# A change to a kernel

A Trainium2 kernel in Tile. Each change is traced through the code before it is run; then its result is given, and at the end why.

## The inputs

From the reference program:

~~~python
D_MODEL = 2048
BATCH = 1
SEQ = 256
DEPTH = 1
D_MIX = D_MODEL
SSD_WIDTH = D_MIX // 2
ATT_WIDTH = D_MIX - SSD_WIDTH
SSD_HEAD_DIM = 64
SSD_HEADS = SSD_WIDTH // SSD_HEAD_DIM
SSD_GROUPS = 2
SSD_STATE = 128
SSD_CHUNK = 128
CONV_WIDTH = 4
CONV_CH = SSD_WIDTH + 2 * SSD_GROUPS * SSD_STATE
ATT_HEAD_DIM = 64
ATT_HEADS = ATT_WIDTH // ATT_HEAD_DIM
ATT_KV_HEADS = 4
ATT_GROUP = ATT_HEADS // ATT_KV_HEADS
KV_WIDTH = ATT_KV_HEADS * ATT_HEAD_DIM
CMP_BLOCK = 32
CMP_STRIDE = 16
CMP_HIDDEN = 256
SEL_BLOCK = 64
N_SELECT = 16
WINDOW = 512
Q_BLOCK = 128
N_BRANCH = 3
ROPE_THETA = 500000.0
ROPE_DIM = ATT_HEAD_DIM // 4
D_FF = -((-8 * D_MODEL) // (3 * 256)) * 256
NORM_EPS = 1e-6
NEG_INF = -1e30
FORCE_SCORE = 1e4
IN_WIDTHS = (SSD_WIDTH, CONV_CH, SSD_HEADS, ATT_WIDTH, KV_WIDTH, KV_WIDTH, KV_WIDTH, KV_WIDTH, KV_WIDTH, KV_WIDTH, ATT_HEADS * N_BRANCH)
D_IN = sum(IN_WIDTHS)
D_MIX_2 = D_MODEL
D_FOX = D_MIX_2 // 2
D_HGRN = D_MIX_2 - D_FOX
FOX_HEADS = 8
def setup_inputs(seed=0):
    out = dict(first_inputs(seed))
    for name, value in second_inputs(seed + 1).items():
        if name != "x":
            out[name + "_2"] = value
    return out
def setup_inputs(seed=0):
    import zlib
    import numpy as np
    out = dict(_drawn_inputs(seed))
    spreads = {}
    factors = {'conv_b': 2.723,
     'cmp_pe_k': 8.0,
     'g_mix_pre_2': 2.698,
     'g_hgrn_out_2': 34.892,
     'g_mix_post_2': 32.732,
     'g_ffn_pre_2': 41.439,
     'conv_b_2': 40.329,
     'g_ffn_post_2': 187.303,
     'g_ple_in_2': 189.705,
     'g_ple_post_2': 200.0}
    for name, (base, spread) in spreads.items():
        noise = np.random.default_rng([zlib.crc32(name.encode()), seed]).standard_normal(out[name].shape)
        drawn = base * np.exp(spread * noise) if base else spread * noise
        out[name] = jnp.asarray(drawn.astype(out[name].dtype))
    for name, factor in factors.items():
        out[name] = (out[name] * factor).astype(out[name].dtype)
    return out
~~~

## The kernel

This version passes the check below. Parts that the changes do not touch are left out, as marked.

~~~python
from contextlib import ExitStack
import numpy as np
import concourse.bass as bass
import concourse.tile as tile
from concourse import mybir
F32 = mybir.dt.float32
F32R = mybir.dt.float32r
U32 = mybir.dt.uint32
AF = mybir.ActivationFunctionType
OP = mybir.AluOpType
AX = mybir.AxisListType
T = 256
D = 2048
KD = D // 128
FF = 5632
NF = FF // 128
EPS = 1e-6
NEG = -1e30
HEADS = 16
# ... lines 20 to 27 stand in the diff
def _columns(table, spec):
    at = 0
    for name, n in spec:
        table[name] = (at, at + n)
        at += n
    return at
N_PAR = _columns(PAR, [
# ... lines 35 to 41 stand in the diff
    ("ident", 128), ("tri", 128), ("ones", 128), ("after", 128), ("cos", 16), ("sin", 16),
    ("causal", 256), ("cmp_bias", 30), ("cmp_keep", 30), ("diag8", 8), ("hg", 768),
])
def constants():
    c = np.zeros((128, N_CST), np.float32)
    def put(name, a):
        lo, hi = CST[name]
        c[:len(a), lo:hi] = np.asarray(a, np.float32).reshape(len(a), hi - lo)
    i = np.arange(128)
    put("ident", np.eye(128))
# ... lines 52 to 71 left out
    put("hg", hg)
    return c
class Net:
    def __init__(self, ctx, tc, a, out):
        self.tc, self.nc, self.a, self.out = tc, tc.nc, a, out
        self.fix = ctx.enter_context(tc.tile_pool(name="fix", bufs=1))
# ... lines 78 to 86 stand in the diff
        return (eng or self.nc.vector).tensor_tensor(out, x, y, op=op)
    def stt(self, out, x, s, y, op0, op1, **kw):
        return self.nc.vector.scalar_tensor_tensor(out, x, s, y, op0=op0, op1=op1, **kw)
    def ts(self, out, x, s1, s2, op0, op1=None, eng=None):
        kw = {} if op1 is None else {"op1": op1}
        return (eng or self.nc.vector).tensor_scalar(out, x, s1, s2, op0=op0, **kw)
    def mm(self, out, l, r, start=True, stop=True):
        return self.nc.tensor.matmul(out, l, r, start=start, stop=stop, skip_group_check=True)
    def slot(self, shape, name, dt=F32, tag="keep"):
        return self.big.tile(shape, dt, name=name, tag=tag, bufs=SLOTS[tag][0])
    def small(self, shape, name):
        return self.wk.tile(shape, F32, name=name, tag="m1", bufs=6)
    def bank(self, shape, name="m", tag="a"):
        return self.mp.tile(shape, F32, name=name, tag=tag, bufs=BANKS[tag])
    def reserve(self, t):
# ... lines 102 to 108 stand in the diff
    def cst(self, name, rows=128):
        lo, hi = CST[name]
        return self.cst_t[:rows, lo:hi]
    def operand(self, n, name, tag="keep"):
        per = SLOTS[tag][1] // 2
        tiles = [self.slot([128, per, 2, T], f"{name}{i}", F32R, tag) for i in range(-(-n // per))]
        return [tiles[k // per][:, k % per] for k in range(n)]
    def hidden(self, name):
        return self.operand(28, name) + self.operand(16, name + "w", "work")
    def split(self, xs, k, x, gain=None):
        t = xs[k]
        if gain is None:
            self.act(t[:, 0], x)
            self.tt(t[:, 1], x, t[:, 0].bitcast(F32), OP.subtract)
        else:
            self.act(t[:, 0], x, scale=gain)
            self.stt(t[:, 1], x, gain, t[:, 0].bitcast(F32), OP.mult, OP.subtract)
    def weights(self, src, n):
        nc = self.nc
        raw = self.ring.tile([128, RING], F32, name="raw", tag="raw", bufs=4)
        hi = self.ring.tile([128, RING], F32R, name="hi", tag="hi")
        lo = self.ring.tile([128, RING], F32R, name="lo", tag="lo")
# ... lines 131 to 137 left out
    def lin_b(self, src, ft, ks, xs, step):
        ps = self.st.tile([128, 2, T], F32, name="psb", tag="st")
        k0, last = ks[0], ks[-1]
        for at in range(k0, last + 1, step):
            n = min(step, last + 1 - at)
            with self.urgent():
                hi, lo = self.weights(src[ft, :, at:at + n, :], n * 128)
# ... lines 145 to 150 left out
    def lead_b(self, src, n, xs, feed=None):
        ps = [self.st.tile([128, 2, T], F32, name=f"psl{f}", tag="st") for f in range(n)]
        for at in range(0, KD, 2):
            if feed:
                feed(at)
            with self.urgent():
                hi, lo = self.weights(src[:n, :, at:at + 2, :].rearrange("f p k c -> p f (k c)"), n * 256)
# ... lines 158 to 164 left out
    def joined(self, ps):
        c = self.wk.tile([128, T], F32, name="jc", tag="jc")
        self.act(c, ps[:, 1])
        m = self.wk.tile([128, T], F32, name="jm", tag="jm")
        self.tt(m, ps[:, 0], c, OP.add)
        return m
    def lin_a(self, src, c, w, xs, step, ps=None):
        if ps is None:
            ps = [self.st.tile([128, 512], F32, name=f"psa{i}", tag="st") for i in range(2)]
        for at in range(0, len(xs), step):
# ... lines 175 to 185 stand in the diff
                    self.mm(p, xh, l, start=False, stop=False)
                    self.mm(p, xl, h, start=False, stop=k == len(xs) - 1)
        return ps
    def scaled(self, out, ps, r):
        self.turn ^= 1
        if self.turn:
            self.act(out, ps, scale=r)
        else:
            self.ts(out, ps, r, None, OP.mult)
    def chunk(self, src, c, w, xs, step, r, dst):
        ps = self.lin_a(src, c, w, xs, step)
        lo, hi = c * w, (c + 1) * w
        with self.urgent():
            for b, e, t, at in dst:
                x, y = max(lo, b), min(hi, e)
                if x < y:
                    for i in range(2):
                        self.scaled(t[:, i, at + x - b:at + y - b], ps[i][:, x - lo:y - lo], r[:, i:i + 1])
    def sum_squares(self, acc, k, x, scale=1.0):
        if k == 0:
            self.act(acc, x, AF.Square, scale=scale)
        else:
            sq = self.wk.tile([128, T], F32, name="sq", tag="sq", bufs=2)
            self.act(sq, x, AF.Square, scale=scale)
# ... lines 210 to 216 stand in the diff
        if n > 16:
            self.act(r, m, AF.Ln)
            self.act(r, r, AF.Exp, scale=-0.5)
        else:
            self.tt(r, m, self.mhalf[:, :n], OP.pow, self.nc.gpsimd)
        self.tt(q, r, r, OP.mult)
        self.stt(q, q, -0.5, m, OP.mult, OP.mult)
        self.stt(r, q, 1.5, r, OP.add, OP.mult)
        return r
    def across(self, acc, name, tag):
        p = self.bank([128, T], name, tag) if tag else self.st.tile([128, T], F32, name=name, tag="st")
        self.mm(p, self.cst("ones"), acc)
# ... lines 229 to 236 stand in the diff
            self.mm(p[:, i:i + 1], rb[:1, i * 128:(i + 1) * 128], self.cst("ones", 1)[:, :1])
        r = self.fix.tile([128, 2], F32, name=name, tag="rcol", bufs=2)
        self.nc.vector.tensor_copy(r, p)
        return r
    def flip(self, out, x):
        self.nc.tensor.transpose(out, x, self.cst("ident")[:x.shape[0], :x.shape[0]])
    def moved(self, out, ps):
        self.turn ^= 1
        if self.turn:
            self.act(out, ps)
        else:
            self.nc.vector.tensor_copy(out, ps)
    def load(self):
        nc = self.nc
        self.par_t = self.fix.tile([128, N_PAR], F32, name="par")
        self.cst_t = self.fix.tile([128, N_CST], F32, name="cst")
        self.h = self.fix.tile([128, KD, T], F32, name="h")
        self.mhalf = self.fix.tile([128, 16], F32, name="mhalf")
        nc.vector.memset(self.mhalf, -0.5)
        with self.urgent():
            nc.sync.dma_start(self.par_t[:, :16], self.a["par"][:, :16])
    def first_operand(self):
        self.acc = self.fix.tile([128, T], F32, name="acc0", tag="acc", bufs=2)
        self.xs = self.operand(KD, "xs", "operand")
        def feed(k):
            nc = self.nc
# ... lines 263 to 270 stand in the diff
        return feed
    def feature_tile(self, out, src, ft, xs, rb):
        ps = self.lin_b(src, ft, range(KD), xs, 8)
        with self.urgent():
            self.tt(out, self.joined(ps), rb, OP.mult)
    def cmp_columns(self):
        self.kc = self.slot([128, 4, T], "kc")
        for ft in range(4):
            self.feature_tile(self.kc[:, ft], self.a["w_cmp"], ft, self.xs, self.rb)
# ... lines 280 to 291 stand in the diff
        nc, a = self.nc, self.a
        g = []
        for v in range(2):
            pe = self.par("pe_v" if v else "pe_k").rearrange("p (a k) -> p a k", a=2)
            g0 = self.slot([128, 2, 2, 16, 16], f"g0{v}", tag="work")
            nc.gpsimd.memset(g0[:, :, :, N_CMP:], 0.0)
            for f in range(2):
                src = self.kc[:, 2 * v + f]
                for par in range(2):
# ... lines 301 to 311 left out
        for at in range(0, 16, 4):
# ... lines 313 to 335 left out
    def cmp_tables(self):
        nc = self.nc
        hid, w2 = self.compressed()
        p = self.bank([128, 4, 16], "kcmp")
        for k in range(2):
            self.mm(p.rearrange("p g i -> p (g i)"), w2[:, 0, k].rearrange("p a d -> p (a d)"), hid[:, k, :64],
                    start=k == 0, stop=k == 1)
        self.kb = self.fix.tile([128, 4, 2, 15], F32, name="kb")
        nc.gpsimd.memset(self.kb, 0.0)
        for s in range(2):
            nc.vector.tensor_copy(self.kb[s * 64:(s + 1) * 64, :, s], p[s * 64:(s + 1) * 64, :, :N_CMP])
        self.vb = []
        hv = hid[:, :, 64:].rearrange("p k (g i) -> p k g i", g=4)
        for half in range(2):
            p = self.bank([120, 64], "vcmp")
            hh = self.small([128, 2, 2, 4, 15], "hh")
            for k in range(2):
                nc.vector.tensor_copy(hh[:, k], hv[:, k, 2 * half:2 * half + 2, None, :N_CMP].to_broadcast([128, 2, 4, 15]))
            for k in range(2):
                self.mm(p, hh[:, k].rearrange("p g j i -> p (g j i)"), w2[:, 1, k, 0], start=k == 0, stop=k == 1)
            v = self.small([120, 64], "vc")
            nc.vector.tensor_copy(v, p)
            vb = self.misc[:120, 512 * half:512 * half + 512].rearrange("p (h d) -> p h d", h=8)
            self.tt(vb, v[:, None, :].to_broadcast([120, 8, 64]),
                    self.cst("diag8", 120)[:, :, None].to_broadcast([120, 8, 64]), OP.mult)
            self.vb.append(vb)
# ... lines 362 to 368 left out
    def rope(self, dst, src, n, tag):
        c = self.cst("cos").rearrange("p (a d) -> p a d", a=2)[:, :, None, :].to_broadcast([128, 2, n, 8])
        s = self.cst("sin").rearrange("p (a d) -> p a d", a=2)[:, :, None, :].to_broadcast([128, 2, n, 8])
        t = [self.small([128, 2, 16, 8], f"rp{i}")[:, :, :n] for i in range(4)]
        x1, x2 = src[:, :, :, 0:8], src[:, :, :, 8:16]
        self.tt(t[0], x1, c, OP.mult)
        self.tt(t[1], x2, s, OP.mult)
        self.tt(t[2], x2, c, OP.mult)
        self.tt(t[3], x1, s, OP.mult)
        for d in dst:
            self.tt(d[:, :, :, 0:8], t[0], t[1], OP.subtract)
            self.tt(d[:, :, :, 8:16], t[2], t[3], OP.add)
    def flipped_pairs(self, src, name):
        out = self.slot([128, 8, T], name)
        for j in range(0, 8, 2):
            p = self.bank([128, 2, 2, 128], "fl", "b")
            for q in range(2):
                for i in range(2):
# ... lines 387 to 408 stand in the diff
        for i in range(2):
            p = self.bank([128, 16, 15], "cs")
            for j in range(8):
                self.mm(p[:, 2 * j:2 * j + 2], qu[:, j, i * 128:(i + 1) * 128], self.kb[:, j // 2])
            s = self.small([128, 16, 15], "cmps")
            mx = self.small([128, 16], "cmpm")
            bias = self.cst("cmp_bias").rearrange("p (a i) -> p a i", a=2)[:, i, None, :].to_broadcast([128, 16, 15])
            keep = self.cst("cmp_keep").rearrange("p (a i) -> p a i", a=2)[:, i, None, :].to_broadcast([128, 16, 15])
            self.tt(s, p, bias, OP.add)
            nc.vector.tensor_reduce(mx, s, axis=AX.X, op=OP.max)
            self.tt(s, s, mx[:, :, None].to_broadcast([128, 16, 15]), OP.subtract)
            self.act(s, s, AF.Exp, scale=0.125)
            nc.vector.tensor_reduce(mx, s, axis=AX.X, op=OP.add)
            nc.vector.reciprocal(mx, mx)
            self.tt(mx, mx, self.gate[:, i, :, 0], OP.mult)
            self.tt(s, s, keep, OP.mult)
            self.tt(s, s, mx[:, :, None].to_broadcast([128, 16, 15]), OP.mult)
            pt = self.bank([120, 2, 128], "cpt", "b")
            for half in range(2):
                self.flip(pt[:, half], s[:, 8 * half:8 * half + 8].rearrange("p h i -> p (h i)"))
            t = self.misc[:120, 1024 + 256 * i:1280 + 256 * i].rearrange("p (a t) -> p a t", a=2)
            self.moved(t, pt)
            self.pc.append(t)
# ... lines 432 to 435 left out
    def nsa_group(self, g, i, ma):
# ... lines 437 to 442 left out
        for q in range(2):
            scores = self.slot([128, 2, 2, T], "ns", tag="work")
            st = self.small([128, 2, 2, 2], "nst")
            for j in range(2):
# ... lines 447 to 450 left out
                for r in range(2):
                    x, lo, s = scores[:, j, r, :n], st[:, 0, j, r:r + 1], st[:, 1, j, r:r + 1]
# ... lines 453 to 479 left out
    def to_operand(self, xs, k0, src, gain=None):
        for j in range(0, 8, 2):
            p = self.bank([128, 2, 2, 128], "fl", "b")
            for q in range(2):
                for i in range(2):
                    self.flip(p[:, q, i], src[:, i, (j + q) * 128:(j + q + 1) * 128])
            for q in range(2):
                x = p[:, q].rearrange("p a b -> p (a b)")
                self.split(xs, k0 + j + q, x, None if gain is None else gain[:, j + q:j + q + 1])
    def ssd_columns(self):
        a = self.a
        cw = self.par("conv_w").rearrange("p (f j) -> p f j", j=4)
        cb = self.par("conv_b")
        self.xc = self.slot([128, 8, T], "xc")
        self.bc = self.slot([128, 4, T], "bc", tag="work")
        feed = self.first_operand()
        lead = self.lead_b(a["w_xbc"], 3, self.xs, feed)
        for ft in range(12):
# ... lines 498 to 508 stand in the diff
            with self.urgent():
                self.act(y, u, AF.Identity, scale=cw[:, ft, 3:4], bias=cb[:, ft:ft + 1])
                for s in range(1, 4):
                    self.stt(y[:, s:], u[:, :T - s], cw[:, ft, 3 - s:4 - s], y[:, s:], OP.mult, OP.add)
            if ft % 4 == 3:
# ... lines 514 to 523 stand in the diff
        def row(name):
            return self.par(name)[:, None, :].to_broadcast(n)
        x, e, q, s2 = (self.small(n, f"dt_{s}") for s in "xeqs")
        self.dt = self.fix.tile(n, F32, name="dt")
        self.tt(x, self.ug[:, :, 48:64], row("dt_bias"), OP.add)
        self.stt(e, x, -1.0, x, OP.mult, OP.min)
        self.act(e, e, AF.Exp)
        self.ts(q, e, 2.0, None, OP.add)
# ... lines 532 to 538 left out
        self.ts(x, x, 0.0, None, OP.max)
        self.stt(self.dt, q, 2.0, x, OP.mult, OP.add)
        al = self.fix.tile([128, 16], F32, name="al")
        self.act(al, self.par("a_log"), AF.Exp)
        self.adt = self.fix.tile(n, F32, name="adt")
        self.stt(self.adt, self.dt, -1.0, al[:, None, :].to_broadcast(n), OP.mult, OP.mult)
        p = self.bank([128, 3, 16], "ac")
        for c in range(2):
            self.mm(p[:, c], self.cst("tri"), self.adt[:, c])
# ... lines 548 to 556 stand in the diff
            for f in range(0, 8, 4):
# ... lines 558 to 564 stand in the diff
        for g in range(2):
            self.flip(p[:, g], self.bc[:, g, :128])
        self.misc2 = self.slot([128, 2048], "misc2")
        bt = self.misc2[:, 512:768].rearrange("p (g s) -> p g s", g=2)
# ... lines 569 to 575 stand in the diff
            self.mm(p, bt[:, g], xd[:, 8 * g:8 * g + 8].rearrange("p h d -> p (h d)"))
            self.moved(st[:, g], p)
        self.state = st
        p = self.bank([128, 2, 2, 128], "cb")
        for g in range(2):
            for c in range(2):
                s = slice(c * 128, (c + 1) * 128)
                self.mm(p[:, g, c], self.bc[:, g, s], self.bc[:, 2 + g, s])
        self.cbm = self.misc2[:, :512].rearrange("p (g s) -> p g s", g=4)
# ... lines 585 to 630 stand in the diff
        self.tt(h, h, ps[:, 1], OP.add)
    def ffn_hidden(self, gate, up):
        self.act(gate, gate, AF.Silu)
        v = self.wk.tile([128, T], F32, name="hv", tag="hv")
        self.tt(v, gate, up, OP.mult)
        return v
    def block1(self):
        a = self.a
        self.load()
        self.ssd_columns()
        self.att_columns([0])
        self.ssd_steps()
        self.ssd_tokens()
# ... lines 644 to 665 stand in the diff
            with self.urgent():
                self.add_to_h(ft, ps)
# ... lines 668 to 673 stand in the diff
                if ft == 0:
                    rb = self.norm(acc, "n1", "c")
                g = self.joined(pg)
                self.tt(g, g, rb, OP.mult)
                self.act(g, g, AF.Silu)
            pu = self.lin_b(a["w_up"], ft, range(KD), xs, 8)
            with self.urgent():
                u = self.joined(pu)
                self.tt(u, u, rb, OP.mult)
# ... lines 683 to 685 left out
    def between(self, hs):
# ... lines 687 to 689 left out
        acc = self.fix.tile([128, T], F32, name="acc2", tag="acc", bufs=2)
        acc_w = self.fix.tile([128, T], F32, name="acc3", tag="acc", bufs=2)
        self.xs = self.operand(KD, "x2", "operand")
        for ft in range(KD):
# ... lines 694 to 722 left out
    def hgrn_head(self, h, f, q):
# ... lines 724 to 730 left out
        self.act(t, t, AF.Ln, bias=1.0)
# ... lines 732 to 769 left out
        st = w[:, :2].rearrange("p a b -> p (a b)")[:, :384].rearrange("p (c t) -> p c t", c=3)
# ... lines 771 to 814 left out
    def fox(self, ms):
# ... lines 816 to 824 left out
        self.act(t, t, AF.Ln, bias=1.0)
        self.stt(uf, uf, 0.0, t, OP.min, OP.subtract)
        scale = 128.0 ** -0.5
        self.ts(uf, uf, -(128.0 ** 0.5), None, OP.mult)
        lo, hi = CST["tri"][0], CST["ones"][1]
        tri2, tri = self.cst_t[:, lo:hi], self.cst("tri")
        mask = self.cst("causal")
        for h in range(8):
# ... lines 833 to 844 left out
            st = self.small([128, 2, 2], "fst")
            for c, (b, e, m) in enumerate(((0, 128, mask[:, 128:]), (128, 384, mask))):
                nc.vector.tensor_tensor_reduce(p[:, b:e], ps[:, b:e], m, op0=OP.add, op1=OP.min, scale=-scale,
                                               scalar=3e38, accum_out=st[:, 0, c:c + 1])
                self.act(p[:, b:e], p[:, b:e], AF.Exp, scale=-1.0, bias=st[:, 0, c:c + 1],
                         accum_out=st[:, 1, c:c + 1])
            nc.vector.reciprocal(st[:, 1], st[:, 1])
            for c, (b, e) in enumerate(((0, 128), (128, 384))):
                self.ts(p[:, b:e], p[:, b:e], st[:, 1, c:c + 1], None, OP.mult)
            pt = self.bank([128, 3, 128], "fpt", "b")
            for c in range(3):
                self.flip(pt[:, c], p[:, 128 * c:128 * c + 128])
            t = w[:, :384]
            self.moved(t, pt.rearrange("p a b -> p (a b)"))
            o = self.bank([128, T], "fo", "c")
            v = self.fv[:, :, 128 * h:128 * h + 128]
            self.mm(o, v[:, 0], t[:, :256], stop=False)
            self.mm(o[:, 128:], v[:, 1], t[:, 256:], start=False)
            self.split(ms, h, o)
    def add_normed(self, y, acc, name, xs, gain, acc2):
        rb = self.norm(acc, name)
        for k in range(KD):
            t = self.wk.tile([128, T], F32, name="jm", tag="jm")
            h = self.h[:, k]
            self.tt(t, y[k], rb, OP.mult)
            self.tt(h, h, t, OP.add)
            self.split(xs, k, h, gain[:, k:k + 1])
            self.sum_squares(acc2, k, h)
    def wide(self, name, tag="keep"):
        t = [self.slot([128, 8, T], f"{name}{i}", tag=tag) for i in range(2)]
        return [x[:, k] for x in t for k in range(8)]
    def column(self, name):
        return self.fix.tile([128, T], F32, name=name, tag="acc", bufs=2)
    def project(self, pr, c, tags):
        ps = [self.bank([128, 512], f"pj{c}{i}", t) for i, t in enumerate(tags)]
        return self.lin_a(self.a["w_proj"], c, 512, pr, 2, ps)
    def mixed(self):
        a = self.a
        self.hgrn()
        ms = self.operand(8, "mf")
# ... lines 885 to 889 left out
        ms = ms + self.operand(8, "mh")
        self.to_operand(ms, 8, self.ob)
        for ft in range(KD):
# ... lines 893 to 896 left out
        acc = self.column("acc4")
        for ft in range(KD):
# ... lines 899 to 905 left out
    def ffn2(self, mix, acc):
        a = self.a
        xs, acc2 = self.operand(KD, "xg", "operand"), self.column("acc5")
        with self.urgent():
            self.add_normed(mix, acc, "n4", xs, self.par("ffn_pre"), acc2)
        cw = self.par("conv_w2").rearrange("p (f j) -> p f j", j=3)
        cb = self.par("conv_b2")
        hs = self.hidden("hg")
        rb, gate = None, None
        lead = self.lead_b(a["w_up2"], 3, xs)
        for n in range(2 * NF):
            ft = n // 2 + NF * (n % 2)
            ps = lead[n] if n < len(lead) else self.lin_b(a["w_up2"], n, range(KD), xs, 8)
            with self.urgent():
                if rb is None:
                    rb = self.norm(acc2, "n5")
                u = self.joined(ps)
                self.tt(u, u, rb, OP.mult)
                y = self.wk.tile([128, T], F32, name="cv", tag="cv", bufs=3)
                self.act(y, u, AF.Identity, scale=cw[:, ft, 2:3], bias=cb[:, ft:ft + 1])
                for s in (1, 2):
                    self.stt(y[:, s:], u[:, :T - s], cw[:, ft, 2 - s:3 - s], y[:, s:], OP.mult, OP.add)
                if n % 2 == 0:
                    self.act(y, y, AF.Silu)
                    gate = y
                else:
                    self.tt(y, gate, y, OP.mult)
                    self.split(hs, n // 2, y)
        ff = self.wide("ff", "operand")
        acc = self.column("acc6")
        for ft in range(KD):
# ... lines 937 to 943 left out
    def block2(self):
        a, nc = self.a, self.nc
        mix, acc = self.mixed()
# ... lines 947 to 952 left out
        ff, acc = self.ffn2(mix, acc)
# ... lines 954 to 963 left out
        xs, acc2 = self.operand(KD, "xp"), self.column("acc7")
        with self.urgent():
            self.add_normed(ff, acc, "n6", xs, self.par("ple_in"), acc2)
        rows = self.slot([128, 2048], "rows")
        nc.scalar.dma_start(rows, a["row"])
        ss = self.fix.tile([128, 2, 4], F32, name="ess")
        eg = [self.slot([128, 2, 1024], f"eg{i}") for i in range(1)] + [late]
        r = None
        ht = []
        for c in range(4):
            ps = self.lin_a(a["w_pg"], c, 512, xs, 2)
            with self.urgent():
                if r is None:
                    r = self.columns(self.norm(acc2, "n7"), "r7")
                for i in range(2):
                    g = self.slot([128, 512], "sig", tag="work")
                    self.act(g, ps[i], AF.Sigmoid, scale=r[:, i:i + 1])
                    e = eg[c // 2][:, i, 512 * (c % 2):512 * (c % 2) + 512]
                    self.tt(e, g, early[c][i] if c < 2 else e, OP.mult)
                    self.act(g, e, AF.Square, accum_out=ss[:, i, c:c + 1])
                    self.tt(e, e, rows[:, 512 * c:512 * c + 512], OP.mult, nc.gpsimd)
            if c < 2:
                t = self.slot([128, 2, 1024], f"ht{c}", tag="operand" if c else "keep")
                ht.append(t)
                for k in range(0, 8, 2):
                    p = self.bank([128, 2, 2, 128], "fl")
# ... lines 990 to 994 left out
        with self.urgent():
            nc.vector.tensor_reduce(s, ss, axis=AX.X, op=OP.add)
            r = self.rsqrt(s, 2, "n8r", 1.0 / D)
            for c in range(4):
                for i in range(2):
                    at = slice(512 * (c % 2), 512 * (c % 2) + 512)
# ... lines 1001 to 1011 left out
def tiles_b(w, cols):
    w = w[:, cols]
    k, n = w.shape
    return np.ascontiguousarray(w.reshape(k // 128, 128, n // 128, 128).transpose(2, 1, 0, 3))
def tiles_a(w, width):
    k, n = w.shape
    return np.ascontiguousarray(w.reshape(k // 128, 128, n // width, width).transpose(2, 1, 0, 3))
def by_feature(v):
    return np.asarray(v).reshape(-1, 128).T
def layout(i):
    i = {k: np.asarray(v) for k, v in i.items()}
    p = np.zeros((128, N_PAR), np.float32)
    def put(name, v):
        lo, hi = PAR[name]
        p[:, lo:hi] = v
    for name, key in (("attn", "attn_norm_w"), ("ffn", "ffn_norm_w"), ("final", "final_norm_w"),
                      ("mix_pre", "g_mix_pre_2"), ("mix_post", "g_mix_post_2"), ("ffn_pre", "g_ffn_pre_2"),
                      ("ffn_post", "g_ffn_post_2"), ("ple_in", "g_ple_in_2"),
                      ("conv_b", "conv_b"), ("ssd_norm", "ssd_norm_w"), ("conv_b2", "conv_b_2")):
        put(name, by_feature(i[key]))
    put("conv_w", i["conv_w"][0].reshape(4, 12, 128).transpose(2, 1, 0).reshape(128, 48))
    put("conv_w2", i["conv_w_2"][0].reshape(3, 88, 128).transpose(2, 1, 0).reshape(128, 264))
# ... lines 1034 to 1050 stand in the diff
    d["cmp_w2"] = np.ascontiguousarray(np.broadcast_to(w2, (2, 128, 2, 2, 64)))
    for key in ("w_out", "w_gate", "w_up", "w_down"):
        d[key] = tiles_b(i[key][0], slice(None))
    w = i["w_in_2"][0]
    d["w_fq"], d["w_fk"] = tiles_b(w, slice(0, 1024)), tiles_b(w, slice(1024, 2048))
    d["w_fv"] = tiles_a(w[:, 2048:3080], 344)
    d["w_hq"], d["w_hf"] = tiles_b(w, slice(3080, 4104)), tiles_b(w, slice(4104, 5128))
    d["w_hi"], d["w_hg"] = tiles_a(w[:, 5128:6152], 512), tiles_a(w[:, 6152:], 512)
    d["w_out2"], d["w_down2"] = tiles_b(i["w_out_2"][0], slice(None)), tiles_b(i["w_down_2"][0], slice(None))
# ... lines 1060 to 1077 left out
~~~

## The check

Each version is built for the chip and then run in the instruction-level simulator with its race detector on. The run must end, and the outputs must be finite and agree with the reference within bounds. A version can fail by a data race, a semaphore race, a deadlock, NaN or inf, wrong values, a read of memory that it has not written, or a refusal by the build. The simulator fills memory that was never written with NaN and refuses most reads of bytes that still belong to an earlier tile. Tile gives a tile its slot at its first write; tiles of one tag take their slots in the order in which the code first writes them, while other ready work may be reordered; a deadlock over slots is found when the kernel is built.

## Change 1, to the kernel above

~~~diff
--- before.py
+++ after.py
@@ -20,8 +20,9 @@
 N_CMP = 15
 WA = 424
 RING = 1024
-LATE = 6
-BANKS = {"a": 2, "b": 1, "c": 1}
+Q = {"z": 4000, "ws": 4000, "wa": 4000}
+LATE = 12
+BANKS = {"a": 2, "b": 2, "c": 1}
 SLOTS = {"keep": (7, 8), "operand": (4, 8), "work": (8, 4)}
 PAR = {}
 CST = {}
@@ -35,7 +36,7 @@
     ("attn", 16), ("ffn", 16), ("final", 16), ("mix_pre", 16), ("mix_post", 16), ("ffn_pre", 16),
     ("ffn_post", 16), ("ple_in", 16),
     ("conv_w", 48), ("conv_b", 12), ("ssd_norm", 8), ("conv_w2", 264), ("conv_b2", 88),
-    ("pe_k", 32), ("pe_v", 32), ("dt_bias", 16), ("a_log", 16), ("d_skip", 16), ("b_fox", 8),
+    ("pe_k", 32), ("pe_v", 32), ("dt_bias", 16), ("a_log", 16), ("d_skip", 8), ("b_fox", 8),
     ("g_hgrn", 128),
 ])
 N_CST = _columns(CST, [
@@ -78,9 +79,9 @@
         self.big = ctx.enter_context(tc.tile_pool(name="big", bufs=1))
         self.ring = ctx.enter_context(tc.tile_pool(name="ring", bufs=3))
         self.wk = ctx.enter_context(tc.tile_pool(name="wk", bufs=2))
-        self.st = ctx.enter_context(tc.tile_pool(name="st", bufs=4, space=bass.MemoryType.PSUM))
+        self.st = ctx.enter_context(tc.tile_pool(name="st", bufs=8 - sum(BANKS.values()), space=bass.MemoryType.PSUM))
         self.mp = ctx.enter_context(tc.tile_pool(name="mp", bufs=2, space=bass.MemoryType.PSUM))
-        self.turn = 0
+        self.turn, self.ahead = 0, 4000
     def act(self, out, in_, f=AF.Copy, **kw):
         return self.nc.scalar.activation(out, in_, f, **kw)
     def tt(self, out, x, y, op, eng=None):
@@ -102,7 +103,7 @@
         t = t[:, 0, :1] if len(t.shape) == 3 else t[:, :1]
         self.nc.gpsimd.memset(t.bitcast(F32), 0.0)
     def urgent(self):
-        return self.tc.high_priority(offset=4000)
+        return self.tc.high_priority(offset=self.ahead)
     def par(self, name):
         lo, hi = PAR[name]
         return self.par_t[:, lo:hi]
@@ -175,11 +176,11 @@
             n = min(step, len(xs) - at)
             with self.urgent():
                 hi, lo = self.weights(src[c, :, at:at + n, :], n * w)
-            for j in range(n):
-                k = at + j
-                x = xs[k]
-                h, l = hi[:, j * w:(j + 1) * w], lo[:, j * w:(j + 1) * w]
-                for i in range(2):
+            for i in range(2):
+                for j in range(n):
+                    k = at + j
+                    x = xs[k]
+                    h, l = hi[:, j * w:(j + 1) * w], lo[:, j * w:(j + 1) * w]
                     p = ps[i][:, :w]
                     xh, xl = x[:, 0, i * 128:(i + 1) * 128], x[:, 1, i * 128:(i + 1) * 128]
                     self.mm(p, xh, h, start=k == 0, stop=False)
@@ -210,7 +211,8 @@
             self.tt(acc, acc, sq, OP.add, self.nc.vector if k == KD - 1 else self.nc.gpsimd)
     def rsqrt(self, p, n, name, scale, out=None):
         if n > 16:
-            r, m, q = out, self.small([128, n], name + "m"), self.small([128, n], name + "q")
+            r = out
+            m, q = (self.wk.tile([128, n], F32, name=name + x, tag="jm") for x in "mq")
         else:
             r, m, q = (self.fix.tile([128, n], F32, name=name + x, tag=f"rs{n}{x}", bufs=3) for x in "rmq")
         self.ts(m, p, scale, EPS, OP.mult, OP.add)
@@ -229,8 +231,8 @@
         return p
     def row(self, name):
         return self.fix.tile([128, T], F32, name=name, tag="rbc", bufs=2)
-    def norm(self, acc, name, tag=None):
-        return self.rsqrt(self.across(acc, name + "s", tag), T, name, 1.0 / D, self.row(name))
+    def norm(self, acc, name, tag=None, scale=1.0 / D):
+        return self.rsqrt(self.across(acc, name + "s", tag), T, name, scale, self.row(name))
     def columns(self, rb, name, tag=None):
         p = self.bank([128, 2], name, tag) if tag else self.st.tile([128, 2], F32, name=name, tag="st")
         for i in range(2):
@@ -263,8 +265,8 @@
             with self.urgent():
                 nc.sync.dma_start(self.h[:, k:k + 2], self.a["x"][:, k:k + 2])
                 if k == LATE:
-                    nc.scalar.dma_start(self.cst_t, self.a["cst"])
-                    nc.scalar.dma_start(self.par_t[:, 16:], self.a["par"][:, 16:])
+                    nc.sync.dma_start(self.cst_t, self.a["cst"])
+                    nc.sync.dma_start(self.par_t[:, 16:], self.a["par"][:, 16:])
                 for j in (k, k + 1):
                     self.split(self.xs, j, self.h[:, j], self.par("attn")[:, j:j + 1])
                     self.sum_squares(self.acc, j, self.h[:, j])
@@ -280,12 +282,14 @@
     def att_columns(self, chunks):
         if 0 in chunks:
             self.ug = self.fix.tile([128, 2, 72], F32, name="ug")
+            self.uq = self.slot([128, 2, 1024], "uq")
+            self.dst = [(0, 72, self.ug, 0), (72, 1096, self.uq, 0)]
+        elif 2 in chunks:
             self.uk = self.slot([128, 2, 512], "uk", tag="work")
-            self.dst = [(0, 72, self.ug, 0), (72, 584, self.uk, 0)]
+            self.dst.append((1096, 1608, self.uk, 0))
         else:
-            self.uq = self.slot([128, 2, 1024], "uq")
             self.uv = self.slot([128, 2, 512], "uv", tag="work")
-            self.dst += [(584, 1608, self.uq, 0), (1608, 2120, self.uv, 0)]
+            self.dst.append((1608, 2120, self.uv, 0))
         for c in chunks:
             self.chunk(self.a["w_att"], c, WA, self.xs, 2, self.r, self.dst)
     def compressed(self):
@@ -387,22 +391,20 @@
                     self.flip(p[:, q, i], src[:, i, (j + q) * 128:(j + q + 1) * 128])
             self.moved(out[:, j:j + 2].rearrange("p a b -> p (a b)"), p.rearrange("p a b c -> p (a b c)"))
         return out
-    def nsa_operands(self):
-        nc = self.nc
+    def nsa_queries(self):
         self.gates()
-        self.misc = self.slot([128, 2048], "misc")
+        qu = self.flipped_pairs(self.uq, "qu")
+        q = self.uq.rearrange("p a (n d) -> p a n d", n=16)
+        self.rope([q], q, 16, "q")
+        self.qt = self.flipped_pairs(self.uq, "qt")
+        self.cmp_scores(qu)
+    def nsa_keys(self):
         kd = self.slot([128, 2, 8, 2, 64], "kd")
         src = self.uk.rearrange("p a (n d) -> p a n d", n=8)
         for i in range(2):
             self.moved(kd[:, i], src[:, i, :, None, :].to_broadcast([128, 8, 2, 64]))
         self.rope([kd[:, :, :, 0], kd[:, :, :, 1]], src, 8, "k")
         self.kt = self.flipped_pairs(kd.rearrange("p a n c d -> p a (n c d)"), "kt")
-        qu = self.flipped_pairs(self.uq, "qu")
-        self.cmp_tables()
-        self.cmp_scores(qu)
-        q = self.uq.rearrange("p a (n d) -> p a n d", n=16)
-        self.rope([q], q, 16, "q")
-        self.qt = self.flipped_pairs(self.uq, "qt")
     def cmp_scores(self, qu):
         nc = self.nc
         self.pc = []
@@ -498,11 +500,10 @@
             u = self.wk.tile([128, T], F32, name="cu", tag="cv", bufs=3)
             if ft < 3:
                 with self.urgent():
-                    m = self.joined(lead[ft])
                     if ft == 0:
                         self.rb = self.norm(self.acc, "n0", "c")
                         self.r = self.columns(self.rb, "r0", "c")
-                    self.tt(u, m, self.rb, OP.mult)
+                    self.tt(u, self.joined(lead[ft]), self.rb, OP.mult)
             else:
                 self.feature_tile(u, a["w_xbc"], ft, self.xs, self.rb)
             y = self.xc[:, ft] if ft < 8 else self.bc[:, ft - 8]
@@ -514,10 +515,6 @@
                 y = self.xc[:, ft - 3:ft + 1] if ft < 8 else self.bc
                 y = y.rearrange("p a b -> p (a b)")
                 self.act(y, y, AF.Silu)
-    def z_columns(self):
-        self.z = self.slot([128, 2, 1024], "z")
-        for c in range(2):
-            self.chunk(self.a["w_z"], c, 512, self.xs, 2, self.r, [(0, 1024, self.z, 0)])
     def ssd_steps(self):
         nc = self.nc
         n = [128, 2, 16]
@@ -548,9 +545,8 @@
         self.mm(p[:, 2], self.cst("after"), self.adt[:, 0])
         self.acum = self.fix.tile([128, 3, 16], F32, name="acum")
         nc.vector.tensor_copy(self.acum, p)
-        self.ea = self.fix.tile([128, 2, 16], F32, name="ea")
-        self.act(self.ea, self.acum[:, 1:3], AF.Exp)
-        self.tt(self.ea[:, 1], self.ea[:, 1], self.dt[:, 0], OP.mult)
+        self.ea = self.fix.tile([128, 16], F32, name="ea")
+        self.act(self.ea, self.acum[:, 2], AF.Exp)
     def ssd_tokens(self):
         self.xt = self.slot([128, 2, 1024], "xt")
         for c in range(2):
@@ -558,7 +554,9 @@
                 p = self.bank([128, 4, 128], "fl", "b")
                 for j in range(4):
                     self.flip(p[:, j], self.xc[:, f + j, c * 128:(c + 1) * 128])
-                self.moved(self.xt[:, c, f * 128:(f + 4) * 128], p.rearrange("p a b -> p (a b)"))
+                self.tt(self.xt[:, c, f * 128:(f + 4) * 128].rearrange("p (h d) -> p h d", d=64),
+                        p.rearrange("p a (h d) -> p (a h) d", d=64),
+                        self.dt[:, c, 2 * f:2 * f + 8, None].to_broadcast([128, 8, 64]), OP.mult)
     def ssd_states(self):
         nc = self.nc
         p = self.bank([128, 2, 128], "fl", "b")
@@ -569,7 +567,7 @@
         self.moved(bt, p)
         xd = self.slot([128, 16, 64], "xdd", tag="work")
         self.tt(xd, self.xt[:, 0].rearrange("p (h d) -> p h d", h=16),
-                self.ea[:, 1, :, None].to_broadcast([128, 16, 64]), OP.mult)
+                self.ea[:, :, None].to_broadcast([128, 16, 64]), OP.mult)
         st = self.slot([128, 2, 512], "stt", tag="work")
         for g in range(2):
             p = self.bank([128, 512])
@@ -585,46 +583,60 @@
         self.tt(self.cbm, p.rearrange("p g c l -> p (g c) l"), self.cst("tri")[:, None, :].to_broadcast([128, 4, 128]), OP.mult)
     def ssd_mix(self):
         nc = self.nc
-        self.y = self.slot([128, 2, 1024], "y")
+        self.y = self.slot([128, 8, T], "y")
         for c in range(2):
-            self.tt(self.y[:, c].rearrange("p (h d) -> p h d", h=16),
-                    self.xt[:, c].rearrange("p (h d) -> p h d", h=16),
-                    self.par("d_skip")[:, :, None].to_broadcast([128, 16, 64]), OP.mult, nc.gpsimd)
-        for c in range(2):
+            at = slice(128 * c, 128 * c + 128)
             for g in range(2):
-                yp = self.bank([128, 8, 64], "yp", "c")
+                yp = self.bank([128, 4, 128], "yp", "c")
                 dec = self.slot([128, 8, 128], "dec", tag="work")
+                er = self.slot([128, 4, 128], "er", tag="work") if c else None
                 for q in range(2):
                     ap = self.bank([128, 4, 128], "ar")
                     d = dec[:, 4 * q:4 * q + 4]
                     for j in range(4):
                         h = 8 * g + 4 * q + j
                         self.mm(ap[:, j], self.adt[:, c, h:h + 1].to_broadcast([128, 128]), self.cst("tri"))
-                        self.ts(d[:, j], ap[:, j], self.acum[:, c, h:h + 1], 0.0, OP.subtract, OP.min)
-                    self.act(d, d, AF.Exp)
+                        a = self.acum[:, c, h:h + 1]
+                        if j < 2:
+                            self.ts(d[:, j], ap[:, j], a, 0.0, OP.subtract, OP.min)
+                        else:
+                            self.act(d[:, j], ap[:, j], AF.Relu, scale=-1.0, bias=a)
+                    self.act(d[:, :2], d[:, :2], AF.Exp)
+                    self.act(d[:, 2:], d[:, 2:], AF.Exp, scale=-1.0)
+                    if c:
+                        for s in range(2):
+                            rows = slice(64 * s, 64 * s + 64)
+                            self.act(er[rows, 2 * q:2 * q + 2], ap[rows].rearrange("p (a s) l -> p a s l", s=2)[:, :, s], AF.Exp)
+                    self.tt(d, d, self.cbm[:, 2 * g + c, None, :].to_broadcast([128, 4, 128]), OP.mult)
                     for j in range(4):
                         h = 8 * g + 4 * q + j
-                        self.stt(d[:, j], self.cbm[:, 2 * g + c], self.dt[:, c, h:h + 1], d[:, j], OP.mult, OP.mult)
-                        self.mm(yp[:, 4 * q + j], d[:, j], self.xt[:, c, 64 * h:64 * h + 64])
-                y = self.y[:, c, 512 * g:512 * (g + 1)]
-                self.tt(y, y, yp.rearrange("p h d -> p (h d)"), OP.add)
-                if c == 1:
-                    op = self.bank([128, 8, 64], "yo", "b")
-                    self.mm(op.rearrange("p h d -> p (h d)"), self.bc[:, 2 + g, 128:], self.state[:, g])
-                    t = dec[:, :4].rearrange("p a (b d) -> p (a b) d", d=64)
-                    self.tt(t, op, self.ea[:, 0, 8 * g:8 * g + 8, None].to_broadcast([128, 8, 64]), OP.mult)
-                    self.tt(y, y, t.rearrange("p h d -> p (h d)"), OP.add, nc.gpsimd)
-    def ssd_gate(self):
-        ss = self.fix.tile([128, 2], F32, name="yss")
-        for c in range(2):
-            self.act(self.z[:, c], self.z[:, c], AF.Silu)
-        for c in range(2):
-            y = self.y[:, c]
-            self.tt(y, y, self.z[:, c], OP.mult)
-            self.act(self.z[:, c], y, AF.Square, accum_out=ss[:, c:c + 1])
-        r = self.rsqrt(ss, 2, "yr", 1.0 / 1024)
-        for c in range(2):
-            self.scaled(self.y[:, c], self.y[:, c], r[:, c:c + 1])
+                        o = yp[64 * (j % 2):64 * (j % 2) + 64, 2 * q + j // 2]
+                        self.mm(o, self.xt[:, c, 64 * h:64 * h + 64], d[:, j])
+                for j in range(4):
+                    k = 4 * g + j
+                    self.stt(self.y[:, k, at], self.xc[:, k, at], self.par("d_skip")[:, k:k + 1], yp[:, j], OP.mult, OP.add)
+                if c:
+                    op = self.bank([128, 4, 128], "yo", "b")
+                    for j in range(4):
+                        self.mm(op[:, j], self.state[:, g, 128 * j:128 * j + 128], self.bc[:, 2 + g, 128:])
+                    self.tt(er, er, op, OP.mult)
+                    y = self.y[:, 4 * g:4 * g + 4, at]
+                    self.tt(y, y, er, OP.add, nc.gpsimd)
+    def ssd_gate(self, ms):
+        z = self.slot([128, 8, T], "z")
+        acc = self.column("acc8")
+        for ft in range(8):
+            self.feature_tile(z[:, ft], self.a["w_z"], ft, self.xs, self.rb)
+            if ft % 4 == 3:
+                v = z[:, ft - 3:ft + 1].rearrange("p a b -> p (a b)")
+                with self.urgent():
+                    self.act(v, v, AF.Silu)
+                    for k in range(ft - 3, ft + 1):
+                        y = self.y[:, k]
+                        self.tt(y, y, z[:, k], OP.mult)
+                        self.split(ms, k, y, self.par("ssd_norm")[:, k:k + 1])
+                        self.sum_squares(acc, k, y)
+        return self.norm(acc, "yn", None, 1.0 / 1024)
     def add_to_h(self, ft, ps):
         h = self.h[:, ft]
         self.tt(h, h, ps[:, 0], OP.add)
@@ -644,22 +656,26 @@
         self.ssd_states()
         self.ssd_mix()
         self.cmp_columns()
-        self.att_columns(range(1, 5))
-        self.nsa_operands()
-        self.z_columns()
-        self.ssd_gate()
+        self.misc = self.slot([128, 2048], "misc")
+        self.cmp_tables()
+        self.att_columns([1, 2])
+        self.nsa_queries()
+        self.att_columns([3, 4])
+        self.nsa_keys()
         ms = self.operand(8, "ms")
-        for t in (ms[0], ms[4]):
-            self.reserve(t)
-        self.to_operand(ms, 0, self.y, self.par("ssd_norm"))
+        rb = self.ssd_gate(ms)
         ma = [self.slot([128, 4, 2, T], f"ma{i}", F32R) for i in range(2)]
         self.nsa_attention(ma)
         ms = ms + [t[:, k] for t in ma for k in range(4)]
+        self.ahead = Q["ws"]
         for ft in range(KD):
             ps = self.lin_b(a["w_out"], ft, range(8), ms, 8)
             with self.urgent():
-                self.add_to_h(ft, ps)
+                m = self.joined(ps)
+                self.tt(m, m, rb, OP.mult)
+                self.tt(self.h[:, ft], self.h[:, ft], m, OP.add, self.nc.gpsimd)
         acc = self.fix.tile([128, T], F32, name="acc1", tag="acc", bufs=2)
+        self.ahead = Q["wa"]
         xs = self.operand(KD, "xf", "operand")
         for ft in range(KD):
             ps = self.lin_b(a["w_out"], ft, range(8, 16), ms, 8)
@@ -668,6 +684,7 @@
                 self.split(xs, ft, self.h[:, ft], self.par("ffn")[:, ft:ft + 1])
                 self.sum_squares(acc, ft, self.h[:, ft])
         hs = self.hidden("hs")
+        self.ahead = 4000
         for ft in range(NF):
             pg = self.lin_b(a["w_gate"], ft, range(KD), xs, 8)
             with self.urgent():
@@ -1034,17 +1051,18 @@
     for name, key in (("pe_k", "cmp_pe_k"), ("pe_v", "cmp_pe_v")):
         pe = i[key][0].reshape(16, 2, 64).transpose(2, 1, 0).reshape(64, 32)
         put(name, np.concatenate([pe, pe], 0))
-    for name, key in (("dt_bias", "dt_bias"), ("a_log", "a_log"), ("d_skip", "d_skip"), ("b_fox", "b_fox_f_2"),
+    for name, key in (("dt_bias", "dt_bias"), ("a_log", "a_log"), ("b_fox", "b_fox_f_2"),
                       ("g_hgrn", "g_hgrn_out_2")):
         put(name, np.broadcast_to(i[key][0][None], (128, i[key].shape[-1])))
+    put("d_skip", by_feature(np.repeat(i["d_skip"][0], 64)))
     d = {"x": np.ascontiguousarray(i["x"][0].reshape(T, KD, 128).transpose(2, 1, 0)), "par": p, "cst": constants()}
     w = i["w_in"][0]
     d["w_cmp"] = tiles_b(w, slice(3600, 4112))
     d["w_att"] = tiles_a(np.concatenate([
         w[:, 5136:5184], w[:, 2560:2576], np.zeros((D, 8), np.float32),
-        w[:, 4112:4368], w[:, 4624:4880], w[:, 2576:3600], w[:, 4368:4624], w[:, 4880:5136]], 1), WA)
+        w[:, 2576:3600], w[:, 4112:4368], w[:, 4624:4880], w[:, 4368:4624], w[:, 4880:5136]], 1), WA)
     d["w_xbc"] = tiles_b(w, slice(1024, 2560))
-    d["w_z"] = tiles_a(w[:, :1024], 512)
+    d["w_z"] = tiles_b(w, slice(0, 1024))
     d["cmp_w1"] = np.ascontiguousarray(
         np.stack([i["cmp_w1_k"][0], i["cmp_w1_v"][0]]).reshape(2, 16, 128, 256).transpose(0, 2, 1, 3))
     w2 = np.stack([i["cmp_w2_k"][0], i["cmp_w2_v"][0]]).reshape(2, 2, 128, 1, 64).transpose(0, 2, 1, 3, 4)
~~~

### Trace

1. The diff, hunk by hunk.
 - Constants: `Q` is added, `LATE` goes 6→12, `BANKS["b"]` goes 1→2, and `d_skip` goes from 16 to 8 columns.
 - `st` pool: `bufs=4` becomes `8 - sum(BANKS.values())`. `urgent` uses `self.ahead`.
 - `lin_a`: loops i and j are swapped.
 - `rsqrt` for n > 16: m and q move from tag `m1` (6 slots) to `wk` tag `jm` (pool default 2). `norm` gains a scale.
 - `first_operand`: the two late loads move to the sync queue.
 - `att_columns`: new order (`ug`, `uq`, `uk`, `uv`), with `w_att` reordered to match. `nsa_operands` is split in two.
 - `ssd_columns`: `joined` now comes after `norm`. `ea` shrinks and `xt` carries dt.
 - `ssd_mix`: output is feature-major, and tile `er` is added. `ssd_gate` is feature-major and writes `ms` directly.
 - `block1`: new order, no `reserve`, and the row scale is applied after `w_out`.
 - `layout`: `d_skip` and `w_z`.

2. Constants. `d_skip` takes 8 columns, and `by_feature(np.repeat(..., 64))` gives [128, 8]. `LATE` = 12 is met by k stepping 0, 2, …, 14. The gain in `self.par("attn")` is in columns 0..15, loaded by `load`. The first use of `ident` and `ones` follows the feed in the printed code, so Tile orders them behind the load.

3. PSUM. 2+2+1 = 5 banks go to `mp`, leaving 3 for `st`. The total is 8 banks, as the Trainium skill's PSUM page gives. A `psl` tile [128, 2, 256] fp32 is 2048 bytes, one bank. So every place that holds several `st` tiles needs a count against 3.

4. `lin_a` holds 2 `st` tiles. With i outside, each bank gets `start` at k = 0 and accumulates; at the next `at` it continues. In `block2`, ps takes 2, `norm(acc2, "n7")` takes the third, and `columns` reuses it once `self.ts(m, p, ...)` has read it. That fits.

5. `ssd_columns`: `lead_b(..., 3, ...)` holds all 3 `st` banks. `self.norm(self.acc, "n0", "c")` takes its bank from tag `c`, as does `columns`. m and q take the two `jm` slots, `rsqrt` ends, and then `self.joined(lead[ft])` takes a `jm` slot. No `st` slot is asked for before `lead[0]` is read. This closes.

6. `att_columns`. Chunk 0 covers columns 0..424: `ug` gets 72 and `uq` gets 352. Chunk 2 covers 848..1272: `uq` to 1096, `uk` gets 176. Chunk 3 covers 1272..1696: `uk` to 1608, `uv` gets 88. Chunk 4 ends at 2120. The weights are 72+1024+256+256+256+256 = 2120 columns in that order. `[1, 2]` takes the `elif` and `[3, 4]` the `else`. Correct.

7. Keep slots (7). `xc`, `uq`, `xt`, `misc2`, `y`, `kc`, `misc` make 7. `qu` comes after `ssd_mix`, the last reader of `xc`, `xt` and `misc2`. At `ssd_gate` the live tiles are `y`, `misc`, `qt`, `kt`, `z`, `ms0`, `ms1` = 7, with `kd` dead after `kt`. Then `y` and `z` die and two `ma` tiles enter: 7 again. What `compressed` takes is left out; fewer printed keep tiles are live there than before (`kt` and `qu` are gone). No fault shows.

8. `ssd_mix`, g=0 q=0 j=1: head 1, `o = yp[64:128, 0]`, lhsT `xt` [128, 64], rhs `d[:, 1]` [128, 128]; head 1 is features 64..127 of tile 0. Correct. For g=1 q=1 j=3: head 15, `yp[64:128, 3]`, k = 7. Correct. The Relu path gives max(a−ap, 0), and `Exp` with scale −1 equals exp(min(ap−a, 0)). dt is in `xt` for both the diagonal part and the state; the skip term uses `self.xc` without dt. `er` rows 64s hold head 2a+s: the view `(a s)` gives [64, 2, 128], matching the slice `er[rows, 2q:2q+2]`. The GpSimd add reads `y` and `er`, both SBUF.

9. `ssd_gate`. The gain is applied in `split` and the per-token factor `rb` after the `w_out` half. The factor is common to all features of a token, so it commutes. The scale 1/1024 matches 8×128 features. The `rbc` tag holds `self.rb` and `yn`: 2 slots.

10. Remaining `st` user with a lead: `ffn2`. `lead = self.lead_b(a["w_up2"], 3, xs)` again fills 3 of 3 banks. At n = 0 the code runs `rb = self.norm(acc2, "n5")` with no tag, so `across` takes `self.st.tile(..., tag="st")`, a fourth live `st` tile. Before the change a fourth bank existed. Can a lead bank be freed first? Its only reader is `u = self.joined(ps)`, later in the code but independent of `rb`, so by data alone it could run ahead.

11. What does `joined` need? `self.act(c, ps[:, 1])` can run. The second read is `self.tt(m, ps[:, 0], c, OP.add)`, whose m is the first write of a `jm` tile. Inside `norm`, `rsqrt` now has m and q under `jm` too, and both come earlier in the code. By the order within a tag, `joined`'s m is first written after `n5m` and `n5q`. `n5m` is written by `self.ts(m, p, scale, EPS, ...)`, which reads p, the `st` tile that has no slot.

12. The chain: the matmul into `n5s` waits for a bank of `psl0..2`. Each of those waits for the `jm` write in `joined`, and that one waits behind `n5m`. `n5m` reads `n5s`. Could `lead[1]` or `lead[2]` be freed instead? Their `joined` tiles are later still in `jm`. Could `n5s` be written before the leads? All three are written earlier in the code under the same tag. `urgent` changes only priority, not slots. The cycle stands on every schedule. With the old `m1` tag, or the fourth bank, it would not close.

13. Other places, briefly. `norm(acc, "n1", "c")` uses `mp`, with pg the one `st` tile its code holds. `add_normed` calls `norm` with no lead open. The `yn` norm comes after its last `feature_tile`. None blocks.

14. Weighing: the arithmetic, layouts and keep slots of block 1 close. The fault is in the unchanged `ffn2`, where 3 `st` banks and the shared `jm` tag meet. It is certain and found while the kernel is built, before any value is computed. The forecast is a deadlock over slots.

Verdict before the run: it deadlocks (chance of passing: 5 in 100).

### Result

The version deadlocked.

~~~text
DeadlockException: Deadlock detected!
Tile n5s_16051 (needed by I-16052, InstMatmult from kernel.py::95) is waiting for a slot of tag 'st' of pool 'st' (bufs=3); all of that tag's slots are held by psl0_15904, psl1_15905, psl2_15906.
Tile jc_16084 (needed by I-16085, InstActivation from kernel.py::86) is waiting for a slot of tag 'jc' (without tag= or offset=, a tile's tag is its name) of pool 'wk' (bufs=2); all of that tag's slots are held by jc_16062, jc_16072.
Tile hi_16175 (needed by I-16178, InstActivation from kernel.py::86) is waiting for a slot of tag 'hi' (without tag= or offset=, a tile's tag is its name) of pool 'ring' (bufs=3); all of that tag's slots are held by hi_16096, hi_16118, hi_16153.
Tile raw_16286 (needed by I-16289, InstDMACopy from kernel.py::135) is waiting for a slot of tag 'raw' (without tag= or offset=, a tile's tag is its name) of pool 'ring' (bufs=4); all of that tag's slots are held by raw_16174, raw_16207, raw_16229, raw_16264.
If the tiles on a line above must be live at the same time, raise bufs= for their tag or give some of them another tag.
  line 1091, in kernel: with tile.TileContext(nc, schedule_with_timeline_sim=True) as tc, ExitStack() as ctx:
~~~

## Trying a fix

Steps 10 to 12 found it: `n5s` at `InstMatmult` is the fourth live `st` tile, while `psl0`, `psl1` and `psl2` hold all of bufs=3. The `jc`, `hi` and `raw` lines queue behind it. A repair must take that bank from `mp`; `b` gained one.

~~~diff
--- before.py
+++ after.py
@@ -936,5 +936,5 @@
             with self.urgent():
                 if rb is None:
-                    rb = self.norm(acc2, "n5")
+                    rb = self.norm(acc2, "n5", "b")
                 u = self.joined(ps)
                 self.tt(u, u, rb, OP.mult)
~~~

`n5s` no longer needs a lead bank, so `n5m` and `n5q` are written and `joined` then frees the leads. Left-out code likely holds projection banks across `ffn2`; it worked with one `b` bank, so the second should be free, whereas `c` might be held. The later `n7` holds two `ps` tiles plus one, which fits 3. The risk is a fault further on in block 2, or in values never yet computed; success is likely. Chance of passing: 86 in 100.

The patched version passed the check.

The run confirms that `n5s` from tag `b` removes the deadlock and that the patched version computes values within bounds; it was not run on a chip. The patch cures the fault for the check and keeps the change whole, giving up one `b` bank during `n5`. "A repair must take that bank from `mp`" is too strong: a lead of 2 would also leave an `st` bank. The forecast guessed at left-out lines about held projection banks, which the run does not settle.

## Why change 1 failed

The message and the slot order given with the check supply the rule: a tile asked for before any holder of its tag can be released needs a slot beyond theirs. Before the change `bufs=4` gave `n5s` that slot. The norm's m and q also lay under `m1`, apart from the `jm` tile in `joined`; that this separation alone would have sufficed was not run.

On a chip. The build stops while the instructions are being ordered, so no program exists and nothing reaches a chip.

The trace in hindsight. Steps 10 to 12 decided it and hold: three lead tiles against three `st` banks, with a further one asked for, and the shared `jm` tag holding back `joined`. The message confirms the `st` part by name; it does not print the `jm` part, which rests on the code. Step 7 rested partly on left-out lines of `compressed`; the patched version leaves the keep slots as they were, so its pass settles that doubt for the simulator. The checks of `ssd_mix`, `ssd_gate` and `att_columns` in steps 6, 8 and 9 are likewise borne out by that pass. The closing remark of step 12, that the old `m1` tag alone would avoid the cycle, was not run.

To carry over. When a change leaves a tag with fewer slots, as here with a PSUM bank, count at every place that holds several tiles of that tag which further tile is asked for before the first is released, default tags included. When scratch tiles move to another tag, check whether the releasing instruction writes that same tag later in the code.
